# Transformer block with gated linear recurrence, windowed attention and feed-forward network

A Trainium2 kernel in raw Bass, and a series of changes to it. Each change is traced through the code, then its result is given.

The kernel keeps the activations in `xT` and computes an input projection, a gated linear recurrence, windowed attention, an output projection, a feed-forward loop, a gated side projection and a final norm. All weight matrices but `gate_w` arrive through a four-slot `stage` ring on the sync queue; the scalar engine, or for piece 1 the vector engine, makes the high `F32R` part, the vector engine or GPSIMD the low part, and `passes` multiplies the parts in three matmuls. Squares are taken on the scalar engine, summed by `add_square` and a ones matmul, rooted by `root` and inverted in place by `invert`. Buffers sit at fixed byte offsets and many share bytes: `gl`, `r_lru`, `prob`, `probT` and `bias` all lie in the 16 KB at `G`. Counting semaphores order every engine, with `dve_chain` and `link` ordering dependent vector instructions.

## The inputs

The reference program's inputs, by name, type and shape:

~~~text
x: float32 [1, 1024, 1024]
p: float32 [1, 1, 1024, 256]
g_mix: float32 [1, 1024]
w_in: float32 [1, 1024, 1792]
w_conv: float32 [1, 4, 512]
b_conv: float32 [1, 512]
w_lru_a: float32 [1, 8, 64, 64]
b_lru_a: float32 [1, 512]
w_lru_i: float32 [1, 8, 64, 64]
b_lru_i: float32 [1, 512]
lru_lambda: float32 [1, 512]
sinks: float32 [1, 8]
g_lru_out: float32 [1, 512]
g_attn_out: float32 [1, 512]
w_out: float32 [1, 1024, 1024]
g_ffn: float32 [1, 1024]
w_ff1: float32 [1, 1024, 4096]
w_ff2: float32 [1, 4096, 1024]
g_ple: float32 [1, 1024]
w_ple_gate: float32 [1, 1024, 1024]
w_ple_proj: float32 [1, 256, 1024]
g_final: float32 [1024]
~~~

## The kernel

This version passes the check below. Parts that the changes do not touch are left out, as marked.

~~~python
from contextlib import ExitStack
import numpy as np
import concourse.bass as bass
from concourse import mybir
F32 = mybir.dt.float32
F32R = mybir.dt.float32r
ALU = mybir.AluOpType
ACT = mybir.ActivationFunctionType
AX = mybir.AxisListType
P = 128
SEQ = 1024
D = 1024
KD = D // P
HALF = SEQ // 2
LRU = D // 2
LT = LRU // P
ATT = D // 2
HD = 64
NQ, NKV = 8, 2
CHUNK = 64
KVW = NKV * HD
IN_W = 2 * LRU + ATT + 2 * KVW
FF = 4 * D
PLE = 256
EPS = 1e-6
NEG_INF = -1e30
UNITS = SEQ // (2 * CHUNK)
PAD = CHUNK
PIECE = 2048
HP = PIECE // 2
QP = HP // 2
STAGES = 4
IN_PIECES = IN_W // 256
OUT_PIECES = 4
FF_BLOCK = 256
FF_BLOCKS = FF // FF_BLOCK
GATE_PIECES = D // 256
PARTS = ((0, HALF), (HALF, HALF // 2), (HALF + HALF // 2, HALF // 2))
LAST = len(PARTS) - 1
FF_FIRST = IN_PIECES + OUT_PIECES
GATE_FIRST = FF_FIRST + 2 * FF_BLOCKS
IN_GROUPS = 4 * IN_PIECES
L_GROUPS = 16
A_GROUPS = 16
L0 = IN_GROUPS
A0 = L0 + L_GROUPS
MAIN_GROUPS = A0 + A_GROUPS
IN_BANKS = 4
OUT_BANKS = 3
A_BANKS = (1, 2, 0, 3)
GATE_AT = [5, 9, 13, 17]
H_MIX, H_LRU, H_ATT, H_FFN, H_PLE = 0, 16, 24, 32, 48
SS_MIX, SS_LRU, SS_ATT, SS_FFN, SS_PLE, SS_FIN = 0, 2, 4, 6, 8, 10
SQ_TILES = [8, 8, 4, 4, 4, 4, 8, 8, 8, 8] + [KD] * len(PARTS)
SQ_BY = [sum(SQ_TILES[:n + 1]) for n in range(len(SQ_TILES))]
RING = 2
POOL_OUT, DVE_OUT = (6, 7), (0, 1, 2, 3, 4, 5)
OUT_AT = {14: ((0, 0), (1, 0)), 15: ((2, 0), (3, 0)), 16: ((4, 0),), 17: ((5, 0),), 18: ((6, 0),), 19: ((7, 0),),
          21: ((0, 1), (1, 1)), 22: ((2, 1), (3, 1), (4, 1)), 23: ((5, 1), (6, 1), (7, 1))}
LAST_STORES = (slice(0, 1), slice(1, 3), slice(6, 8), slice(3, 5), slice(5, 6))
RING_FREE = 2
VEC = {}
# ... lines 63 to 66 left out
NVEC = sum(v.stop - v.start for v in VEC.values())
def build(nc, x, p, vectors, gates_w, w_in, w_out, w_ff1, w_ff2, w_ple_gate, w_ple_proj, alibi, out):
    ctx = ExitStack()
    with ctx:
        KB = 1024
        base = -(-(nc.sbuf_base) // 32) * 32
        def at(name, offset, shape, dt=F32):
            return nc.alloc_sbuf_tensor_at(name, shape, dt, offset=base + offset)
        def sem(name):
            return ctx.enter_context(nc.semaphore(name))
        XT, HH, HL, WH, WL, ST = 0, 32 * KB, 64 * KB, 96 * KB, 112 * KB, 128 * KB
        T, Y, G, Q = 144 * KB, 160 * KB, 176 * KB, 192 * KB
        KV = 208 * KB
        xT = at("xT", XT, [P, KD, SEQ])
        h_hi = at("h_hi", HH, [P, KD, SEQ], F32R)
        h_lo = at("h_lo", HL, [P, KD, SEQ], F32R)
        w_hi = at("w_hi", WH, [P, 2, PIECE], F32R)
        w_lo = at("w_lo", WL, [P, 2, PIECE], F32R)
        stage = at("stage", ST, [P, STAGES, HP])
        gate_w = at("gate_w", Q, [P, 2, LT, P])
        sq = at("sq", T, [P, RING, HALF])
        acc = at("acc", T + 4 * KB, [P, SEQ])
        lru_r = at("lru_r", T, [P, SEQ])
        lru_i = at("lru_i", T + 4 * KB, [P, SEQ])
        lru_u = at("lru_u", T + 8 * KB, [P, SEQ])
        lru_x = at("lru_x", T + 12 * KB, [P, SEQ])
        yl = at("yl", Y, [P, LT, SEQ])
        gl = at("gl", G, [P, LT, SEQ])
        r_lru = at("r_lru", G + 12 * KB, [P, SEQ])
        qT = at("qT", Q, [P, SEQ // CHUNK, LT, CHUNK])
        kT = at("kT", KV, [P, PAD + SEQ])
        vT = at("vT", KV + 4 * (PAD + SEQ), [P, PAD + SEQ])
        v_win = at("v_win", T + 8 * KB, [P, SEQ // CHUNK, P])
        prob = at("prob", G, [P, 2, 1024])
        probT = at("probT", G + 8 * KB, [P, 1024])
        bias = at("bias", G + 12 * KB, [P, 512])
        scaled = at("scaled", T + 8 * KB, [P, 2, HALF])
        r_ffn = at("r_ffn", KV, [P, SEQ])
        u_hi = at("u_hi", Y, [P, 2, SEQ], F32R)
        u_lo = at("u_lo", Y + 8 * KB, [P, 2, SEQ], F32R)
        relu = at("relu", G, [P, 2, HALF])
        usq = at("usq", G + 4 * KB, [P, 2, HALF])
        pT = at("pT", G + 8 * KB, [P, 2, SEQ])
        pT_hi = at("pT_hi", T, [P, 2, SEQ], F32R)
        pT_lo = at("pT_lo", T + 8 * KB, [P, 2, SEQ], F32R)
        pw_hi = at("pw_hi", Q, [P, PIECE], F32R)
        pw_lo = at("pw_lo", Q + 8 * KB, [P, PIECE], F32R)
# ... lines 114 to 117 left out
        o_ring = at("o_ring", Y, [P, KD, HALF])
        at_byte = KV + 2 * 4 * (PAD + SEQ)
        small = {}
        for name, shape in (("r_mix", [P, SEQ]), ("ident", [P, P]), ("ones", [P, P]), ("vec", [P, NVEC]),
                            ("nsink", [P, 8]), ("eps", [P, 1]),
                            ("lam", [P, 6, LT]), ("nmax", [P, 2, 8]), ("smax", [P, 2, 8]),
                            ("esink", [P, 2, 8]), ("den", [P, 2, 8])):
            small[name] = at(name, at_byte, shape)
            at_byte += -(-4 * int(np.prod(shape[1:])) // 32) * 32
        r_mix, ident, ones, vec = (small[n] for n in ("r_mix", "ident", "ones", "vec"))
        nsink, eps, lam = (small[n] for n in ("nsink", "eps", "lam"))
        nmax, smax, esink, den = (small[n] for n in ("nmax", "smax", "esink", "den"))
        (v_mix, v_conv, v_bconv, v_ba, v_bi, v_lam, v_lru, v_att, v_ffn, v_ple, v_fin, sink) = (
            vec[:, VEC[n]] for n in VEC)
        c_tanh, c_exp = lam[:, 4, :], lam[:, 5, :]
        bank = [ctx.enter_context(nc.psum_tensor(f"bank{i}", [P, HALF], F32)) for i in range(8)]
        x_in = [sem(f"x_in{i}") for i in range(8)]
        stage_in = [sem(f"stage_in{i}") for i in range(STAGES)]
        vec_in, gatew_in, bias_in, p_in = sem("vec_in"), sem("gatew_in"), sem("bias_in"), sem("p_in")
        first_w_in, first_x_in, last_done = sem("first_w_in"), sem("first_x_in"), sem("last_done")
        first_high, first_low = sem("first_high"), sem("first_low")
        out_ready = [sem(f"out_ready{k}") for k in range(KD)]
        out_done = [sem(f"out_done{pair}") for pair in range(KD // 2)]
        consts, w_split, sq_used, p_ready, pool_chain = (
            sem(n) for n in ("consts", "w_split", "sq_used", "p_ready", "pool_chain"))
        main_done, gates_done, ss_done, vt_done, s_done, pt_done, o_done, ff1_done, ff2_done, gate_done, ple_done = (
            sem(n) for n in ("main_done", "gates_done", "ss_done", "vt_done", "s_done", "pt_done", "o_done",
                             "ff1_done", "ff2_done", "gate_done", "ple_done"))
        w_high, h_high, sq_done, rms_done, lam_exp, gates_sig, lru_tanh, lru_exp, lru_root = (
            sem(n) for n in ("w_high", "h_high", "sq_done", "rms_done", "lam_exp", "gates_sig", "lru_tanh",
                             "lru_exp", "lru_root"))
        gelu_done, vt_read, exp_done, pt0_read, u_high, pp_high, gate_sig, x_scaled = (
            sem(n) for n in ("gelu_done", "vt_read", "exp_done", "pt0_read", "u_high", "pp_high", "gate_sig",
                             "x_scaled"))
        dve_chain, lam_abs, lam_ready, h_ready, main_free, conv_done, lru_m2, state_done = (
            sem(n) for n in ("dve_chain", "lam_abs", "lam_ready", "h_ready", "main_free", "conv_done", "lru_m2",
                             "state_done"))
        y_done, y_normed, s_read, max_done, den_done, pt1_read, o_read, pads_ready = (
# ... lines 156 to 160 left out
        def half(hf):
            return slice(hf * HALF, (hf + 1) * HALF)
        def ffn_number(k, hf):
            return H_FFN + 8 * (k // 4) + 4 * hf + k % 4
        def q_tile(j, hf):
            return qT[:, hf * 8:(hf + 1) * 8, j, :]
        def by_chunk(ap):
            return ap.rearrange("p (c q) -> p c q", q=CHUNK)
        def slot(n):
            return (n - (n > GATE_FIRST)) % 2
# ... lines 171 to 182 left out
        def piece_free(eng, n):
            if n < IN_PIECES:
                eng.wait_ge(main_done, 4 * (n + 1))
            else:
                eng.wait_ge(main_done, IN_GROUPS + 8 * (n - IN_PIECES + 1))
        def tokens(part):
            return slice(PARTS[part][0], sum(PARTS[part]))
        def span(n):
            return (half(n % 2), HALF) if n < SS_FIN else (tokens(n - SS_FIN), PARTS[n - SS_FIN][1])
        def ring_tile(ring, q):
            return ring[:, q % RING, :] if q < SQ_BY[SS_FIN] else ring[:, q % RING, 0:PARTS[LAST][1]]
        def result(k, part):
            first, width = PARTS[part]
            return o_ring[:, k, first % HALF:first % HALF + width]
        def add_square(eng, n, i, ring, total):
            q = SQ_BY[n] - SQ_TILES[n] + i
            if n >= 2 and i == 0:
                eng.wait_ge(ss_done, n - 1)
            eng.wait_ge(sq_done, q + 1)
            if q >= 1:
                eng.wait_ge(sq_used, q)
            dst, src = total[:, span(n)[0]], ring_tile(ring, q)
            if i == 0:
                eng.tensor_copy(dst, src).then_inc(sq_used, 1)
            else:
                eng.tensor_tensor(dst, dst, src, ALU.add).then_inc(sq_used, 1)
        block = ctx.enter_context(nc.Block())
        @block.sync
        def _(sp):
            def load_x(i):
                hf, k = i // 4, 2 * (i % 4)
                sp.dma_start(xT[:, k:k + 2, half(hf)], x.rearrange("(k p) t -> p k t", p=P)[:, k:k + 2, half(hf)]
                             ).then_inc(x_in[i], 16)
            def load_half(s, src):
                if s >= STAGES:
                    sp.wait_ge(w_split, s - STAGES + 1)
                sp.dma_start(stage[:, s % STAGES, :], src).then_inc(stage_in[s % STAGES], 16)
            def load_piece(n, w, i):
                for h in range(2):
                    load_half(2 * n + h, w[i, h])
            sp.dma_start(stage[:, 0, 0:QP], w_in[0, 0, :, 0:QP]).then_inc(first_w_in, 16)
            sp.dma_start(vec[:, :], vectors).then_inc(vec_in, 16)
            sp.dma_start(xT[:, 0, half(0)], x[0:P, half(0)]).then_inc(first_x_in, 16)
            sp.dma_start(stage[:, 0, QP:HP], w_in[0, 0, :, QP:HP]).then_inc(stage_in[0], 16)
            sp.dma_start(xT[:, 1, half(0)], x[P:2 * P, half(0)]).then_inc(x_in[0], 16)
            load_x(1)
            load_half(1, w_in[0, 1])
            load_x(2)
            for i in range(3, 8):
                load_x(i)
            for n in range(1, IN_PIECES):
                load_piece(n, w_in, n)
                if n == 1:
                    sp.dma_start(gate_w[:, :, :, :], gates_w).then_inc(gatew_in, 16)
            load_piece(IN_PIECES, w_out, 0)
            sp.wait_ge(y_normed, LT)
            sp.dma_start(bias[:, :], alibi).then_inc(bias_in, 16)
            for i in range(1, OUT_PIECES):
                load_piece(IN_PIECES + i, w_out, i)
            with sp.Fori(0, FF_BLOCKS) as b:
                for i in range(4):
                    s0 = 2 * FF_FIRST + i
                    sp.wait_ge(w_split, 4 * b + (s0 - STAGES + 1))
                    sp.dma_start(stage[:, s0 % STAGES, :], (w_ff1 if i < 2 else w_ff2)[b, i % 2]
                                 ).then_inc(stage_in[s0 % STAGES], 16)
            for i in range(1 + GATE_PIECES * len(PARTS)):
                if i == 1:
                    load_piece(GATE_FIRST + i, w_ple_proj, 0)
# ... lines 251 to 253 left out
            for part in range(LAST):
                for pair in range(KD // 2):
                    k = 2 * pair
                    sp.wait_ge(out_ready[k], part + 1)
                    sp.wait_ge(out_ready[k + 1], part + 1)
                    sp.dma_start(out_tiles[:, k:k + 2, tokens(part)], result(slice(k, k + 2), part)
                                 ).then_inc(out_done[pair], 16)
            for run in LAST_STORES:
                for k in range(run.start, run.stop):
                    sp.wait_ge(out_ready[k], LAST + 1)
                sp.dma_start(out_tiles[:, run, tokens(LAST)], result(run, LAST)).then_inc(last_done, 16)
            for pair in range(KD // 2):
                sp.wait_ge(out_done[pair], 16 * LAST)
            sp.wait_ge(last_done, 16 * len(LAST_STORES))
        @block.gpsimd
        def _(pool):
            pool.memset(ident[:, :], 0.0).then_inc(pool_chain, 1)
            pool.memset(ones[:, :], 1.0).then_inc(consts, 1)
            pool.memset(eps[:, :], EPS).then_inc(consts, 1)
            pool.wait_ge(pool_chain, 1)
            pool.affine_select(out=ident[:, :], in_=ident[:, :], compare_op=ALU.not_equal, fill=1.0,
                               base=0, pattern=[[-1, P]], channel_multiplier=1).then_inc(consts, 1)
            def low(s, dst=None):
                n = s // 2
                pool.wait_ge(w_high, s + 1)
                o = (s % 2) * HP
                lo, hi = (w_lo[:, slot(n), o:o + HP], w_hi[:, slot(n), o:o + HP]) if dst is None else dst
                pool.tensor_tensor(lo, stage[:, s % STAGES, :], hi, ALU.subtract).then_inc(w_split, 1)
            def sums(n, ring, total):
                for i in range(SQ_TILES[n]):
                    add_square(pool, n, i, ring, total)
            def probs(u):
                pool.wait_ge(den_done, u + 1)
                e = prob[:, u % 2, :].rearrange("p (b k) -> p b k", k=P)
                pool.tensor_tensor(e, e, den[:, u % 2, :].unsqueeze(2).to_broadcast([P, 8, P]),
                                   ALU.mult).then_inc(p_ready, 1)
            pool.wait_ge(w_split, 1)
            low(1)
            for i in range(2, KD):
                add_square(pool, SS_MIX + 1, i, sq, acc)
            for n in range(2, IN_PIECES):
                low(2 * n)
                low(2 * n + 1)
                if n == 5:
                    sums(SS_LRU, sq, acc)
                    sums(SS_LRU + 1, sq, acc)
            low(2 * 7)
            low(2 * 7 + 1)
            probs(0)
            probs(1)
            low(2 * 8)
            low(2 * 8 + 1)
            for p_ in range(8):
                if p_ == 4:
                    low(2 * 9)
                    low(2 * 9 + 1)
# ... lines 310 to 317 left out
            with pool.Fori(0, FF_BLOCKS) as b:
                for i in range(4):
                    s0 = 2 * FF_FIRST + 2 + i
                    n0, o = s0 // 2, (s0 % 2) * HP
                    pool.wait_ge(w_high, 4 * b + (s0 + 1))
                    pool.tensor_tensor(w_lo[:, n0 % 2, o:o + HP], stage[:, s0 % STAGES, :],
                                       w_hi[:, n0 % 2, o:o + HP], ALU.subtract).then_inc(w_split, 1)
            sums(SS_PLE, sq2, acc2)
            s0 = 2 * (GATE_FIRST + 1)
# ... lines 327 to 338 left out
            add_square(pool, SS_FIN + LAST, KD - 2, sq2, acc2)
            pool.wait_ge(x_scaled, KD)
            pool.wait_ge(fin_ready, 1)
            for k in POOL_OUT:
                pool.wait_ge(out_done[k // 2], 16)
                pool.tensor_tensor(result(k, LAST), xT[:, k, tokens(LAST)], r_fin[:, tokens(LAST)], ALU.mult
                                   ).then_inc(out_ready[k], 1)
        @block.tensor
        def _(pe):
            def passes(o, whi, wlo, hh, hl, first, last):
                pe.matmul(o, whi, hh, start=first, stop=False)
                pe.matmul(o, whi, hl, start=False, stop=False)
                return pe.matmul(o, wlo, hh, start=False, stop=last)
# ... lines 352 to 371 left out
            def first_groups(hf):
                g = 2 * hf
                for k in range(KD):
# ... lines 375 to 379 left out
                    for m in range(2):
                        c = k * 256 + m * P
                        last = passes(bank[g + m][:, :], w_hi[:, 0, c:c + P], w_lo[:, 0, c:c + P],
                                      h_hi[:, k, half(hf)], h_lo[:, k, half(hf)], k == 0, k == KD - 1)
                        if k == KD - 1:
                            last.then_inc(main_done, 1)
            def sum_rows(n, total, b):
                pe.wait_ge(sq_used, SQ_BY[n])
                if n >= 1:
                    pe.wait_ge(rms_done, n)
                tok, width = span(n)
                pe.matmul(bank[b][:, 0:width], ones[:, :], total[:, tok], start=True, stop=True
                          ).then_inc(ss_done, 1)
            def gates(j):
                pe.wait_ge(gatew_in, 16)
                pe.wait_ge(conv_done, j + 1)
                for hf in range(2):
                    for i in range(2):
                        b = 4 + 2 * hf + i
                        if j >= 1:
                            pe.wait_ge(gates_sig, 4 * (j - 1) + 2 * hf + i + 1)
                        else:
                            pe.wait_ge(rms_done, SS_MIX + 2)
                        pe.matmul(bank[b][:, :], gate_w[:, i, j, :], lru_x[:, half(hf)], start=True, stop=True
                                  ).then_inc(gates_done, 1)
            def turn_v(i):
                pe.wait_ge(main_free, 4 * 4 + 4)
                pe.wait_ge(pads_ready, 2)
                if i >= 2:
                    pe.wait_ge(vt_read, i - 1)
                else:
                    pe.wait_ge(gates_sig, 16)
                for c in range(4 * i, 4 * i + 4):
                    last = pe.transpose(bank[6 + i % 2][:, (c % 4) * P:(c % 4 + 1) * P],
                                        vT[:, c * CHUNK:c * CHUNK + P], ident[:, :])
                last.then_inc(vt_done, 1)
            def scores(u):
                pe.wait_ge(main_free, IN_GROUPS - (0 if u >= UNITS // 2 else 2))
                for g in range(NKV):
                    if u >= 1:
                        pe.wait_ge(s_read, 2 * (u - 1) + g + 1)
                    else:
                        pe.wait_ge(rms_done, SS_LRU + 2)
                    r = slice(g * HD, (g + 1) * HD)
                    for cp in range(2):
# ... lines 425 to 583 left out
        def _(act):
            def high(s, dst=None):
                n = s // 2
                act.wait_ge(stage_in[s % STAGES], stage_count(s))
                o = (s % 2) * HP
                hi = w_hi[:, slot(n), o:o + HP] if dst is None else dst
                act.activation(hi, stage[:, s % STAGES, :], ACT.Copy).then_inc(w_high, 1)
            def stage_count(s):
                return 16 * (s // STAGES + 1)
            def split_high(i, src, scale, k, hf):
                dst = h_hi[:, k, half(hf)]
                if H_ATT <= i < H_FFN:
                    dst = by_chunk(dst)
                if scale is None:
                    act.activation(dst, src, ACT.Copy).then_inc(h_high, 1)
                else:
                    act.activation(dst, src, ACT.Copy, scale=scale).then_inc(h_high, 1)
            def square(q, ring, src):
                if q >= RING:
                    act.wait_ge(sq_used, q - RING + 1)
                dst = ring_tile(ring, q)
                if SQ_BY[SS_LRU + 1] <= q < SQ_BY[SS_ATT + 1]:
                    dst = by_chunk(dst)
                act.activation(dst, src, ACT.Square).then_inc(sq_done, 1)
            def root(n, b, dst, width):
                act.wait_ge(ss_done, n + 1)
                tok, cols = span(n)
                act.activation(dst[:, tok], bank[b][:, 0:cols], ACT.Sqrt, bias=eps[:, 0:1],
                               scale=1.0 / width).then_inc(rms_done, 1)
            act.wait_ge(consts, 3)
            act.activation(lam[:, 2, :], ones[:, 0:LT], ACT.Square)
            act.wait_ge(first_w_in, 16)
            act.activation(w_hi[:, 0, 0:QP], stage[:, 0, 0:QP], ACT.Copy).then_inc(first_high, 1)
            act.wait_ge(vec_in, 16)
            act.wait_ge(first_x_in, 16)
            for hf in range(2):
                for k in range(KD):
# ... lines 621 to 623 left out
                    square(KD * hf + k, sq, xT[:, k, half(hf)])
                    if hf == 0 and k == 0:
                        act.wait_ge(stage_in[0], 16)
                        act.activation(w_hi[:, 0, QP:HP], stage[:, 0, QP:HP], ACT.Copy).then_inc(w_high, 1)
                    if hf == 0 and k == 2:
                        high(1)
                    if hf == 1 and k == 3:
                        root(SS_MIX, 7, r_mix, D)
            root(SS_MIX + 1, 7, r_mix, D)
            act.wait_ge(w_high, 4)
            act.wait_ge(lam_abs, 1)
            act.activation(lam[:, 1, :], lam[:, 0, :], ACT.Exp, scale=-1.0).then_inc(lam_exp, 1)
            def lru_gates(j):
                if j >= 1:
                    act.wait_ge(state_done, j)
                for hf in range(2):
                    for i, (dst, bv) in enumerate(((lru_r, v_ba), (lru_i, v_bi))):
                        act.wait_ge(gates_done, 4 * j + 2 * hf + i + 1)
                        act.activation(dst[:, half(hf)], bank[4 + 2 * hf + i][:, :], ACT.Sigmoid,
                                       bias=bv[:, j:j + 1]).then_inc(gates_sig, 1)
                act.wait_ge(lam_ready, 1)
                act.wait_ge(gates_sig, 4 * j + 4)
                act.activation(lru_u[:, :], lru_r[:, :], ACT.Tanh, scale=c_tanh[:, j:j + 1]).then_inc(lru_tanh, 1)
                act.wait_ge(lru_tanh, j + 1)
                act.activation(lru_r[:, :], lru_r[:, :], ACT.Exp, scale=c_exp[:, j:j + 1]).then_inc(lru_exp, 1)
            for g in range(IN_GROUPS):
                P_, r = g // 4, g % 4
                if r == 0 and P_ >= 1:
                    n = P_ + 1
                    piece_free(act, n - 2)
                    high(2 * n)
                    high(2 * n + 1)
                if g in GATE_AT:
                    lru_gates(GATE_AT.index(g))
                if g - 1 in GATE_AT:
                    j = GATE_AT.index(g - 1)
                    act.wait_ge(lru_m2, j + 1)
                    act.activation(lru_u[:, :], lru_u[:, :], ACT.Sqrt).then_inc(lru_root, 1)
                if g in (15, 18):
                    for j in (2 * (g == 18), 2 * (g == 18) + 1):
                        act.wait_ge(main_free, 12 if g == 15 else 16)
                        act.activation(gl[:, j, :], gl[:, j, :], ACT.Gelu_apprx_tanh).then_inc(gelu_done, 1)
                if g in (20, 21):
                    hf = g - 20
                    act.wait_ge(state_done, LT)
                    for j in range(LT):
                        act.wait_ge(y_done, j + 1)
                        square(SQ_BY[SS_LRU + hf] - 4 + j, sq, yl[:, j, half(hf)])
                if g in (22, 23):
                    root(SS_LRU + g - 22, 5, r_lru, LRU)
                if 21 <= g < 25:
                    i = g - 21
                    act.wait_ge(vt_done, i + 1)
                    act.wait_ge(state_done, LT)
                    act.activation(v_win[:, 4 * i:4 * i + 4, :], bank[6 + i % 2][:, :].rearrange(
                        "p (c d) -> p c d", d=P), ACT.Copy).then_inc(vt_read, 1)
            def exps(u):
                act.wait_ge(max_done, u + 1)
                for i in range(8):
                    e = prob[:, u % 2, i * P:(i + 1) * P]
                    act.activation(e, e, ACT.Exp, bias=nmax[:, u % 2, i:i + 1],
                                   accum_out=den[:, u % 2, i:i + 1]).then_inc(exp_done, 1)
                act.activation(esink[:, u % 2, :], smax[:, u % 2, :], ACT.Exp).then_inc(exp_done, 1)
            def lru_high(hf):
                act.wait_ge(main_done, IN_GROUPS - 2 + 2 * hf)
                for j in range(LT):
                    act.wait_ge(y_normed, 4 * hf + j + 1)
                    split_high(H_LRU + 4 * hf + j, yl[:, j, half(hf)], None, j, hf)
            lru_high(0)
            exps(0)
            exps(1)
            lru_high(1)
            piece_free(act, 6)
            high(2 * 8)
            high(2 * 8 + 1)
            for u in range(UNITS):
                act.wait_ge(pt_done, 2 * u + 1)
                if u >= 1:
                    act.wait_ge(o_done, u)
                act.activation(probT[:, 0:512], bank[6][:, :], ACT.Copy).then_inc(pt0_read, 1)
                if u == 4:
                    piece_free(act, 7)
                    high(2 * 9)
                    high(2 * 9 + 1)
# ... lines 708 to 724 left out
            def ffn_high(k, hf):
                act.wait_ge(main_free, A0 + 8 * (k // 4) + 4 * hf + k % 4 + 1)
                if k == 0:
                    act.wait_ge(main_done, A0)
                if k == 4:
                    act.wait_ge(main_done, MAIN_GROUPS - 4 + 4 * hf)
                split_high(ffn_number(k, hf), xT[:, k, half(hf)], v_ffn[:, k:k + 1], k, hf)
            def ffn_square(k, hf):
                act.wait_ge(main_free, A0 + 8 * (k // 4) + 4 * hf + k % 4 + 1)
                square(SQ_BY[SS_FFN + hf] - 8 + k, sq, xT[:, k, half(hf)])
# ... lines 735 to 751 left out
            def ff_high(b, i):
                s0 = 2 * FF_FIRST + 2 + i
                n0, o = s0 // 2, (s0 % 2) * HP
                act.wait_ge(stage_in[s0 % STAGES], 16 * b + stage_count(s0))
                act.activation(w_hi[:, n0 % 2, o:o + HP], stage[:, s0 % STAGES, :], ACT.Copy).then_inc(w_high, 1)
            def ff_block(b, first):
                act.wait_ge(y_added, 16 * b + 4)
# ... lines 759 to 770 left out
            for i in range(4):
                k, hf = i % 2, i // 2
                act.activation(pT_hi[:, k, half(hf)], pT[:, k, half(hf)], ACT.Copy).then_inc(pp_high, 1)
            with act.Fori(1, FF_BLOCKS) as b:
                ff_block(b, False)
            def ple_high(hf):
                for k in range(KD):
                    act.wait_ge(y_added, 4 + 16 * (FF_BLOCKS - 1) + KD * hf + k + 1)
                    split_high(H_PLE + KD * hf + k, xT[:, k, half(hf)], v_ple[:, k:k + 1], k, hf)
                    square(SQ_BY[SS_PLE + hf] - 8 + k, sq2, xT[:, k, half(hf)])
            def project_high():
                s0 = 2 * (GATE_FIRST + 1)
                for s in (s0, s0 + 1):
                    high(s, pw_hi[:, (s % 2) * HP:(s % 2 + 1) * HP])
            def gate_high(n):
                high(2 * n)
                high(2 * n + 1)
# ... lines 788 to 793 left out
            def sigmoid(q):
                act.wait_ge(gate_scaled, q + 1)
                g = gt[:, q % 2, 0:PARTS[q // KD][1]]
                act.activation(g, g, ACT.Sigmoid).then_inc(gate_sig, 1)
            def final_square(q):
                act.wait_ge(x_gated, 2 * (q + 1))
                square(SQ_BY[SS_FIN - 1] + q, sq2, xT[:, q % KD, tokens(q // KD)])
            def final_scale(k):
                act.wait_ge(sq_done, SQ_BY[SS_FIN + LAST - 1] + k + 1)
                x_k = xT[:, k, tokens(LAST)]
                act.activation(x_k, x_k, ACT.Copy, scale=v_fin[:, k:k + 1]).then_inc(x_scaled, 1)
            for q in range(len(PARTS) * KD):
                sigmoid(q)
# ... lines 807 to 822 left out
        def _(dve):
            chained = [0]
            def link(ins):
                chained[0] += 1
                ins.then_inc(dve_chain, 1)
                dve.wait_ge(dve_chain, chained[0])
            def split_low(i, src, scale, k, hf):
                dve.wait_ge(h_high, i + 1)
                o, hi = h_lo[:, k, half(hf)], h_hi[:, k, half(hf)]
                if H_ATT <= i < H_FFN:
                    o, hi = by_chunk(o), by_chunk(hi)
                if scale is None:
                    dve.tensor_tensor(o, src, hi, ALU.subtract).then_inc(h_ready, 1)
                else:
                    dve.scalar_tensor_tensor(out=o, in0=src, scalar=scale, in1=hi, op0=ALU.mult,
                                             op1=ALU.subtract).then_inc(h_ready, 1)
            def invert(n, dst):
                dve.wait_ge(rms_done, n + 1)
                link(dve.reciprocal(dst[:, span(n)[0]], dst[:, span(n)[0]]))
            def evac(g):
                n, hf, m = g // 4, (g % 4) // 2, g % 2
                dve.wait_ge(main_done, g + 1)
                if n < 2:
                    dst = yl[:, 2 * n + m, half(hf)]
                elif n < 4:
                    dst = gl[:, 2 * (n - 2) + m, half(hf)]
                elif n == 4:
                    dst = (kT, vT)[m][:, PAD + hf * HALF:PAD + (hf + 1) * HALF]
                else:
                    dst = q_tile(2 * (n - 5) + m, hf)
                src, r = main_bank(g)[0][:, :], r_mix[:, half(hf)]
                if n >= 5:
                    src, r = by_chunk(src), by_chunk(r)
                dve.tensor_tensor(dst, src, r, ALU.mult).then_inc(main_free, 1)
# ... lines 857 to 873 left out
            def conv(j):
# ... lines 875 to 879 left out
                for s in (1, 2, 3):
# ... lines 881 to 886 left out
                    else:
                        ins.then_inc(conv_done, 1)
            def decays(j):
                dve.wait_ge(lru_exp, j + 1)
# ... lines 891 to 895 left out
                dve.tensor_scalar(lru_u[:, :], lru_u[:, :], 1e-34, None, ALU.max).then_inc(lru_m2, 1)
                dve.wait_ge(conv_done, j + 1)
                link(dve.tensor_tensor(lru_x[:, :], lru_i[:, :], lru_x[:, :], ALU.mult))
            def states(j):
                dve.wait_ge(lru_root, j + 1)
                link(dve.tensor_tensor(lru_x[:, :], lru_x[:, :], lru_u[:, :], ALU.mult))
                dve.tensor_tensor_scan(yl[:, j, :], lru_r[:, :], lru_x[:, :], 0.0, ALU.mult, ALU.add
                                       ).then_inc(state_done, 1)
            dve.memset(kT[:, 0:PAD], 0.0).then_inc(pads_ready, 1)
            dve.memset(vT[:, 0:PAD], 0.0).then_inc(pads_ready, 1)
            dve.wait_ge(first_high, 1)
            dve.tensor_tensor(w_lo[:, 0, 0:QP], stage[:, 0, 0:QP], w_hi[:, 0, 0:QP], ALU.subtract
# ... lines 908 to 919 left out
            for k in range(KD):
# ... lines 921 to 923 left out
                if k in (2, 3):
# ... lines 925 to 929 left out
                    dve.wait_ge(w_high, k + 1)
                    dve.tensor_tensor(w_k[1], stage[:, k, :], w_k[0], ALU.subtract).then_inc(w_split, 1)
                if k == 7:
                    invert(SS_MIX, r_mix)
            evac(0)
            evac(1)
            invert(SS_MIX + 1, r_mix)
            evac(2)
            evac(3)
            conv(0)
            decay()
            def multiply_y(j):
                dve.wait_ge(gelu_done, j + 1)
                dve.wait_ge(state_done, j + 1)
                dve.tensor_tensor(yl[:, j, :], yl[:, j, :], gl[:, j, :], ALU.mult).then_inc(y_done, 1)
            def norm_y(hf):
                for j in range(LT):
                    dve.wait_ge(sq_done, SQ_BY[SS_LRU + hf] - 3 + j)
                    dve.scalar_tensor_tensor(out=yl[:, j, half(hf)], in0=yl[:, j, half(hf)],
                                             scalar=v_lru[:, j:j + 1], in1=r_lru[:, half(hf)],
                                             op0=ALU.mult, op1=ALU.mult).then_inc(y_normed, 1)
            def low_y(hf):
                for j in range(LT):
                    dve.wait_ge(y_normed, 4 * hf + j + 1)
                    split_low(H_LRU + 4 * hf + j, yl[:, j, half(hf)], None, j, hf)
            def softmax_front(u):
                if u >= 2:
                    dve.wait_ge(pt_done, 2 * (u - 1))
                s = prob[:, u % 2, :]
                for g in range(NKV):
                    dve.wait_ge(s_done, 2 * u + g + 1)
                    dve.scalar_tensor_tensor(
                        out=s[:, g * 512:(g + 1) * 512].rearrange("p (c k) -> p c k", c=2),
                        in0=bank[4 + g][:, :].rearrange("p (c k) -> p c k", c=2), scalar=HD ** -0.5,
                        in1=bias[:, g * 256:(g + 1) * 256].unsqueeze(1).to_broadcast([P, 2, 256]),
                        op0=ALU.mult, op1=ALU.add).then_inc(s_read, 1)
                dve.wait_ge(s_read, 2 * u + 2)
                blocks = s.rearrange("p (b k) -> p b k", k=P)
                if u == 0:
                    for g in range(NKV):
                        link(dve.memset(s[:, g * 512:g * 512 + 256].rearrange("p (a k) -> p a k", a=2)[:, :, 0:PAD],
                                        NEG_INF))
                nm, sm = nmax[:, u % 2, :], smax[:, u % 2, :]
                link(dve.tensor_reduce(nm, blocks, AX.X, ALU.max))
                link(dve.scalar_tensor_tensor(out=nm, in0=nm, scalar=-1.0, in1=nsink[:, :], op0=ALU.mult,
                                              op1=ALU.min))
                dve.tensor_tensor(sm, sink, nm, ALU.add).then_inc(max_done, 1)
            def softmax_sum(u):
                dve.wait_ge(exp_done, 9 * (u + 1))
                d = den[:, u % 2, :]
                link(dve.tensor_tensor(d, d, esink[:, u % 2, :], ALU.add))
                dve.reciprocal(d, d).then_inc(den_done, 1)
            def read_o(u):
                dve.wait_ge(o_done, u + 1)
                dve.tensor_copy(qT[:, 2 * u:2 * u + 2, :, :],
                                bank[3][:, :].rearrange("p (c j q) -> p c j q", c=2, q=CHUNK)).then_inc(o_read, 1)
            def add_l(g):
                n, hf, m = g // 8, (g % 8) // 4, g % 4
                dve.wait_ge(main_done, L0 + g + 1)
                dst = xT[:, 4 * n + m, half(hf)]
                dve.tensor_tensor(dst, main_bank(L0 + g)[0][:, :], dst, ALU.add).then_inc(main_free, 1)
            for g in range(4, IN_GROUPS - 2):
                if g + 1 in GATE_AT[1:]:
                    conv(GATE_AT.index(g + 1))
                evac(g)
                if g - 1 in GATE_AT:
                    decays(GATE_AT.index(g - 1))
                if g - 2 in GATE_AT:
                    states(GATE_AT.index(g - 2))
                if g == 17:
                    multiply_y(0)
                    multiply_y(1)
                if g == 20:
                    multiply_y(2)
                    multiply_y(3)
                if g == 24:
                    invert(SS_LRU, r_lru)
                    norm_y(0)
            low_y(0)
            dve.wait_ge(bias_in, 16)
            dve.wait_ge(y_done, LT)
            softmax_front(0)
            invert(SS_LRU + 1, r_lru)
            softmax_sum(0)
            softmax_front(1)
            norm_y(1)
            evac(IN_GROUPS - 2)
            evac(IN_GROUPS - 1)
            low_y(1)
            for u in range(UNITS):
                if u >= 1:
                    read_o(u - 1)
                if u + 1 < UNITS:
                    softmax_sum(u + 1)
                add_l(2 * u)
                dve.wait_ge(pt_done, 2 * u + 2)
                if u >= 1:
                    dve.wait_ge(o_done, u)
                dve.tensor_copy(probT[:, 512:1024], bank[7][:, :]).then_inc(pt1_read, 1)
                if u + 2 < UNITS:
                    softmax_front(u + 2)
# ... lines 1031 to 1039 left out
            def add_a(g):
                n, hf, m = g // 8, (g % 8) // 4, g % 4
                dve.wait_ge(main_done, A0 + g + 1)
                s = scaled[:, g % 2, :]
                link(dve.tensor_tensor(s, main_bank(A0 + g)[0][:, :], r_mix[:, half(hf)], ALU.mult))
                dst = xT[:, 4 * n + m, half(hf)]
                dve.tensor_tensor(dst, dst, s, ALU.add).then_inc(main_free, 1)
            def ffn_low(k, hf):
                split_low(ffn_number(k, hf), xT[:, k, half(hf)], v_ffn[:, k:k + 1], k, hf)
# ... lines 1049 to 1068 left out
            def hidden(b, j):
# ... lines 1070 to 1081 left out
                dve.tensor_tensor(u_lo[:, m, half(hf)], usq[:, j % 2, :], u_hi[:, m, half(hf)],
                                  ALU.subtract).then_inc(u_ready, 1)
            def add_ff(b, q):
                hf, m = q // KD, q % KD
                dve.wait_ge(ff2_done, 16 * b + (q + 1))
                dst = xT[:, m, half(hf)]
                dve.tensor_tensor(dst, bank[4 + q % 4][:, :], dst, ALU.add).then_inc(y_added, 1)
            for j in range(4):
                if j == 2:
                    invert(SS_FFN + 1, r_ffn)
                hidden(0, j)
            for q in range(16):
                add_ff(0, q)
                if q >= 12:
# ... lines 1096 to 1098 left out
                    dve.tensor_tensor(pT_lo[:, k, half(hf)], pT[:, k, half(hf)], pT_hi[:, k, half(hf)],
                                      ALU.subtract).then_inc(pp_ready, 1)
            with dve.Fori(1, FF_BLOCKS - 1) as b:
                for j in range(4):
# ... lines 1103 to 1113 left out
            def gate_scale(q):
                part, width = q // KD, PARTS[q // KD][1]
                dve.wait_ge(gate_done, q + 1)
                if q >= 2:
                    dve.wait_ge(x_gated, 2 * (q - 1))
                dve.tensor_tensor(gt[:, q % 2, 0:width], bank[q % 2][:, 0:width], r_mix[:, tokens(part)], ALU.mult
                                  ).then_inc(gate_scaled, 1)
            def gate_add(q):
                width, x_q = PARTS[q // KD][1], xT[:, q % KD, tokens(q // KD)]
                g = gt[:, q % 2, 0:width]
                dve.wait_ge(gate_sig, q + 1)
                dve.wait_ge(ple_done, q + 1)
                dve.tensor_tensor(g, bank[2 + q % 2][:, 0:width], g, ALU.mult).then_inc(x_gated, 1)
                dve.wait_ge(x_gated, 2 * q + 1)
                dve.tensor_tensor(x_q, x_q, g, ALU.add).then_inc(x_gated, 1)
            def out_tile(k, part):
                if part > 0:
                    dve.wait_ge(out_done[k // 2], 16)
                dve.scalar_tensor_tensor(out=result(k, part), in0=xT[:, k, tokens(part)], scalar=v_fin[:, k:k + 1],
                                         in1=r_fin[:, tokens(part)], op0=ALU.mult, op1=ALU.mult
                                         ).then_inc(out_ready[k], 1)
# ... lines 1135 to 1156 left out
def kernel(**inputs):
# ... lines 1158 to 1160 left out
    def pieces(w, kt):
        rows, cols = w.shape
        c = PIECE // kt
        w = w.reshape(rows // (kt * P), 2, kt // 2, P, cols // c, c)
        return np.ascontiguousarray(w.transpose(0, 4, 1, 3, 2, 5).reshape(-1, 2, P, HP))
# ... lines 1166 to 1194 left out
    dist = np.abs(CHUNK + np.tile(np.arange(CHUNK), 2)[:, None] - np.arange(2 * CHUNK)[None, :])
# ... lines 1196 to 1198 left out
    args = {n: nc.dram_tensor(f"in_{n}", a.shape, mybir.dt.from_np(a.dtype), kind="ExternalInput").ap()
            for n, a in arrays.items()}
    out = nc.dram_tensor("out_x", (D, SEQ), F32, kind="ExternalOutput").ap()
# ... lines 1202 to 1205 left out
~~~

## The check

Each version is built for the chip and then run in the instruction-level simulator with its race detector on. The run must end, and the outputs must be finite and agree with the reference within bounds. A version can fail by a data race (a PSUM bank conflict among them), a semaphore race, a deadlock, NaN or inf, wrong values, a read of memory that it has not written, or a refusal by the build. The simulator fills memory that was never written with NaN and refuses most reads of bytes that still belong to an earlier tile.

## Change 1, to the kernel above

~~~diff
--- before.py
+++ after.py
@@ -92,7 +92,7 @@
         lru_x = at("lru_x", T + 12 * KB, [P, SEQ])
         yl = at("yl", Y, [P, LT, SEQ])
         gl = at("gl", G, [P, LT, SEQ])
-        r_lru = at("r_lru", G + 12 * KB, [P, SEQ])
+        r_lru = at("r_lru", G + 4 * KB, [P, SEQ])
         qT = at("qT", Q, [P, SEQ // CHUNK, LT, CHUNK])
         kT = at("kT", KV, [P, PAD + SEQ])
         vT = at("vT", KV + 4 * (PAD + SEQ), [P, PAD + SEQ])
@@ -691,8 +691,8 @@
                     split_high(H_LRU + 4 * hf + j, yl[:, j, half(hf)], None, j, hf)
             lru_high(0)
             exps(0)
+            lru_high(1)
             exps(1)
-            lru_high(1)
             piece_free(act, 6)
             high(2 * 8)
             high(2 * 8 + 1)
@@ -1003,7 +1003,6 @@
                     multiply_y(2)
                     multiply_y(3)
                 if g == 24:
-                    invert(SS_LRU, r_lru)
                     norm_y(0)
             low_y(0)
             dve.wait_ge(bias_in, 16)
~~~

The change moves `r_lru` to `G + 4 * KB`, puts `lru_high(1)` ahead of `exps(1)`, and removes `invert(SS_LRU, r_lru)` before `norm_y(0)`. Two things are to be checked: whether `softmax_front(1)` writes `prob[:, 1, :]` only after `norm_y(1)` has read `r_lru`, and whether `r_lru[:, half(0)]` holds the reciprocal root when `norm_y(0)` reads it.

`prob` is `[P, 2, 1024]` at `G`, so `prob[:, 1, :]` fills `G + 4 KB` to `G + 8 KB`, the very bytes of the moved `r_lru`. The vector engine's order is `softmax_front(0)`, `invert(SS_LRU + 1, r_lru)`, `softmax_sum(0)`, `softmax_front(1)`, `norm_y(1)`. In `softmax_front(1)` the pass with `g` 1 writes `s[:, 512:1024]`, bytes `G + 6 KB` to `G + 8 KB`, which are `r_lru[:, half(1)]`, and the function then waits `s_read` for 4, so the scores have landed.

Putting `lru_high(1)` ahead of `exps(1)` moves only scalar-engine work. `norm_y(1)` still follows, and its `in1=r_lru[:, half(1)]` reads bytes that now belong to `prob`. The simulator refuses that read; a chip would scale `yl` by attention scores.

The second place is also at fault: `norm_y` here takes no reciprocal, and with `invert(SS_LRU, r_lru)` gone none is taken for half 0. That fault executes earlier but spoils only values, which are compared after the run; the refused read stops the run before that.

Verdict: it reads memory that it has not written, or goes out of bounds.

Result: the version read memory that it had not written, or went out of bounds.

~~~text
RuntimeError: Attempt to read data for sbuf tensor r_lru_64 (id: 21) accessed memory that's potentially conflicting with
  - prob_69 (line 74, 
~~~

## Change 2, to the kernel above

~~~diff
--- before.py
+++ after.py
@@ -92,7 +92,7 @@
         lru_x = at("lru_x", T + 12 * KB, [P, SEQ])
         yl = at("yl", Y, [P, LT, SEQ])
         gl = at("gl", G, [P, LT, SEQ])
-        r_lru = at("r_lru", G + 12 * KB, [P, SEQ])
+        r_lru = at("r_lru", G + 4 * KB, [P, SEQ])
         qT = at("qT", Q, [P, SEQ // CHUNK, LT, CHUNK])
         kT = at("kT", KV, [P, PAD + SEQ])
         vT = at("vT", KV + 4 * (PAD + SEQ), [P, PAD + SEQ])
@@ -235,7 +235,7 @@
                 if n == 1:
                     sp.dma_start(gate_w[:, :, :, :], gates_w).then_inc(gatew_in, 16)
             load_piece(IN_PIECES, w_out, 0)
-            sp.wait_ge(y_normed, LT)
+            sp.wait_ge(y_done, LT)
             sp.dma_start(bias[:, :], alibi).then_inc(bias_in, 16)
             for i in range(1, OUT_PIECES):
                 load_piece(IN_PIECES + i, w_out, i)
@@ -691,8 +691,8 @@
                     split_high(H_LRU + 4 * hf + j, yl[:, j, half(hf)], None, j, hf)
             lru_high(0)
             exps(0)
+            lru_high(1)
             exps(1)
-            lru_high(1)
             piece_free(act, 6)
             high(2 * 8)
             high(2 * 8 + 1)
@@ -943,6 +943,7 @@
                 dve.wait_ge(state_done, j + 1)
                 dve.tensor_tensor(yl[:, j, :], yl[:, j, :], gl[:, j, :], ALU.mult).then_inc(y_done, 1)
             def norm_y(hf):
+                invert(SS_LRU + hf, r_lru)
                 for j in range(LT):
                     dve.wait_ge(sq_done, SQ_BY[SS_LRU + hf] - 3 + j)
                     dve.scalar_tensor_tensor(out=yl[:, j, half(hf)], in0=yl[:, j, half(hf)],
@@ -1003,16 +1004,14 @@
                     multiply_y(2)
                     multiply_y(3)
                 if g == 24:
-                    invert(SS_LRU, r_lru)
                     norm_y(0)
             low_y(0)
             dve.wait_ge(bias_in, 16)
             dve.wait_ge(y_done, LT)
             softmax_front(0)
-            invert(SS_LRU + 1, r_lru)
+            norm_y(1)
             softmax_sum(0)
             softmax_front(1)
-            norm_y(1)
             evac(IN_GROUPS - 2)
             evac(IN_GROUPS - 1)
             low_y(1)
~~~

The change moves `r_lru` to `G + 4 * KB`, gates the `bias` load on `y_done`, inverts inside `norm_y`, and runs `norm_y(1)` and `lru_high(1)` earlier. Two things are to be checked: whether every access to `r_lru` falls between the last read of `gl[:, 1, :]` and `softmax_front(1)`'s write of `prob[:, 1, :]`, and whether `y_done` at `LT` covers every earlier use of the bytes `bias` overwrites.

`gl[:, 1, :]`, `r_lru` and `prob[:, 1, :]` all occupy `G + 4 KB` to `G + 8 KB`. `multiply_y(1)` is the last reader of `gl[:, 1, :]` and raises `y_done` to 2. The scalar engine waits `y_done` up to 4 at groups 20 and 21, before `root` first writes `r_lru` at group 22. Each half is inverted once, inside `norm_y`, behind `rms_done` 3 or 4 and a `link`. `norm_y(1)` now precedes `softmax_sum(0)`, whose own `link` waits for an instruction issued after it; the Trainium skill, "PSUM — Partial Sum Buffer", states that the VectorE queue is strict FIFO. So `softmax_front(1)` writes after the last read.

`lru_high(1)` needs `y_normed` 5 to 8. `norm_y(1)` supplies them from `rms_done` 4 and `sq_done` 24, both raised by the scalar engine before `lru_high(0)`. It also waits `main_done` for 28, as before; `exps(1)`, now behind it, raises counts that `softmax_sum(1)` takes up after `low_y(1)`, which needs `lru_high(1)` in either order.

`bias` takes `G + 12 KB` to `G + 14 KB`, formerly the first half of `gl[:, 3, :]`. `evac` fills that tile, the `Gelu_apprx_tanh` pass rewrites it, and `multiply_y(3)` waits `gelu_done` 4, reads it and raises `y_done` to 4. `r_lru` has left those bytes, so `y_done` at `LT` covers them.

Verdict: it passes the check.

Result: the version passed the check.

## Change 3, on top of change 2

~~~diff
--- before.py
+++ after.py
@@ -92,7 +92,7 @@
         lru_x = at("lru_x", T + 12 * KB, [P, SEQ])
         yl = at("yl", Y, [P, LT, SEQ])
         gl = at("gl", G, [P, LT, SEQ])
-        r_lru = at("r_lru", G + 4 * KB, [P, SEQ])
+        r_lru = at("r_lru", G + 12 * KB, [P, SEQ])
         qT = at("qT", Q, [P, SEQ // CHUNK, LT, CHUNK])
         kT = at("kT", KV, [P, PAD + SEQ])
         vT = at("vT", KV + 4 * (PAD + SEQ), [P, PAD + SEQ])
~~~

The change returns `r_lru` from `G + 4 * KB` to `G + 12 * KB` and keeps the `bias` load's wait on `y_done`. Two things are to be checked: whether `r_lru[:, half(1)]` shares no bytes with `bias` or `probT` until `norm_y(1)` has read it, and whether the `bias` load starts only after `norm_y(0)` has last read `r_lru[:, half(0)]`.

`r_lru` at `G + 12 KB` runs to `G + 16 KB`, with `half(1)` from `G + 14 KB` on. `bias` is `[P, 512]`, so it ends at `G + 14 KB`, and `probT` covers `G + 8 KB` to `G + 12 KB`. Half 1 shares bytes with neither, so the first place holds.

`r_lru[:, half(0)]` is exactly the 2 KB of `bias`. The load now stands behind `sp.wait_ge(y_done, LT)`, and `multiply_y(3)` raises `y_done` to 4 in the vector loop at `g == 20`. `root` writes half 0 at group 22 on the scalar engine, waiting `ss_done` for 3, and `norm_y(0)` reads it at `g == 24`. The count 4 thus precedes both uses.

`bias_in` is waited for on the vector engine, after `low_y(0)`, and `root` waits on `ss_done`. The Trainium skill, "DMA: Bandwidth & Descriptors", gives the completion semaphore as the ordering an author has. The transfer into `bias` and the `root` write are therefore unordered writes of the same bytes: either roots stand in for the bias, or the bias replaces the roots.

Verdict: it fails with a data race.

Result: the version failed with a data race.

~~~text
RaceCondition: Single-core race (core 0)
WRITE(r_lru_64) without proper synchronization with prior op WRITE(bias_71) that updates bias_in to 16, but this WRITE only waited on bias_in >= 0. The prior op is SDMA packets on HWDGE queue of SP (qSPDynamicHW) engines 0,1,2,3,4,5,6,7,8,9,10,11,12,13,14,15 (#28 on engine 0).
Prior Instruction I-143 :  SP DMACopy wait:S[y_done]>=4 out=[dt.float32@bias_71_set:[[512, 128], [1, 512]]] in=[dt.float32@in_alibi_set:[[512, 128], [1, 512]]] queue=qSPDynamicHW mode=Copy oob_is_err=True cce_op=AluOpType.bypass single_packet=False ant_dge_precooked=True  update:S[bias_in]+=16
[cut]
~~~

## Change 4, on top of change 2

~~~diff
--- before.py
+++ after.py
@@ -691,8 +691,8 @@
                     split_high(H_LRU + 4 * hf + j, yl[:, j, half(hf)], None, j, hf)
             lru_high(0)
             exps(0)
+            exps(1)
             lru_high(1)
-            exps(1)
             piece_free(act, 6)
             high(2 * 8)
             high(2 * 8 + 1)
@@ -943,7 +943,6 @@
                 dve.wait_ge(state_done, j + 1)
                 dve.tensor_tensor(yl[:, j, :], yl[:, j, :], gl[:, j, :], ALU.mult).then_inc(y_done, 1)
             def norm_y(hf):
-                invert(SS_LRU + hf, r_lru)
                 for j in range(LT):
                     dve.wait_ge(sq_done, SQ_BY[SS_LRU + hf] - 3 + j)
                     dve.scalar_tensor_tensor(out=yl[:, j, half(hf)], in0=yl[:, j, half(hf)],
@@ -1004,6 +1003,7 @@
                     multiply_y(2)
                     multiply_y(3)
                 if g == 24:
+                    invert(SS_LRU, r_lru)
                     norm_y(0)
             low_y(0)
             dve.wait_ge(bias_in, 16)
~~~

The change puts `exps(1)` back ahead of `lru_high(1)`, removes the `invert` inside `norm_y`, and calls `invert(SS_LRU, r_lru)` before `norm_y(0)`. Two things are to be checked: whether each half of `r_lru` has been inverted exactly once when `norm_y` reads it, and whether `exps(1)` can get `max_done` without anything that `lru_high(1)` has yet to supply.

In the version it starts from, both halves of `r_lru` are inverted by the line `invert(SS_LRU + hf, r_lru)` at the head of `norm_y`. This change deletes that line and adds `invert(SS_LRU, r_lru)` at `g == 24`, which covers `span(2)`, that is `half(0)`. Half 0 is inverted once, behind `rms_done` 3. For half 1 the sequence is now `softmax_front(0)`, `norm_y(1)`, `softmax_sum(0)`, and `norm_y(1)` starts straight with its multiplies.

The `root` write of half 1 is nevertheless ordered before that read: `scores(0)` waits `rms_done` for `SS_LRU + 2`, which is 4, and `softmax_front(0)` waits `s_done` for 1 and 2. So `norm_y(1)` reads a finished but uninverted root, and `yl[:, j, half(1)]` is multiplied where it should be divided.

`exps(1)` needs `max_done` 2 from `softmax_front(1)`. That follows `softmax_sum(0)`, which waits `exp_done` for 9 from `exps(0)`, earlier on the scalar queue. `lru_high(1)` feeds `low_y(1)`, which stands after `softmax_front(1)`, so that order closes no circle. The second 512 tokens come out wrong.

Verdict: it gives wrong values.

Result: the version gave wrong values.

~~~text
output 0 (1, 1024, 1024): relative error 3.086e-01 (under 2e-2 is asked for); farthest at (0, 936, 256): -3.1644365787506104 for -0.38749372959136963
~~~

## Change 5, on top of change 2

~~~diff
--- before.py
+++ after.py
@@ -83,7 +83,11 @@
         w_hi = at("w_hi", WH, [P, 2, PIECE], F32R)
         w_lo = at("w_lo", WL, [P, 2, PIECE], F32R)
         stage = at("stage", ST, [P, STAGES, HP])
-        gate_w = at("gate_w", Q, [P, 2, LT, P])
+        gate_w = at("gate_w", KV + 4 * PAD, [P, 2, LT, P])
+        gw_hi = at("gw_hi", Q, [P, 2, LT, P], F32R)
+        gw_lo = at("gw_lo", Q + 4 * KB, [P, 2, LT, P], F32R)
+        gx_hi = at("gx_hi", Q + 8 * KB, [P, SEQ], F32R)
+        gx_lo = at("gx_lo", Q + 12 * KB, [P, SEQ], F32R)
         sq = at("sq", T, [P, RING, HALF])
         acc = at("acc", T + 4 * KB, [P, SEQ])
         lru_r = at("lru_r", T, [P, SEQ])
@@ -133,6 +137,7 @@
         bank = [ctx.enter_context(nc.psum_tensor(f"bank{i}", [P, HALF], F32)) for i in range(8)]
         x_in = [sem(f"x_in{i}") for i in range(8)]
         stage_in = [sem(f"stage_in{i}") for i in range(STAGES)]
+        gw_high, gw_split, gx_high, gx_low = (sem(n) for n in ("gw_high", "gw_split", "gx_high", "gx_low"))
         vec_in, gatew_in, bias_in, p_in = sem("vec_in"), sem("gatew_in"), sem("bias_in"), sem("p_in")
         first_w_in, first_x_in, last_done = sem("first_w_in"), sem("first_x_in"), sem("last_done")
         first_high, first_low = sem("first_high"), sem("first_low")
@@ -291,9 +296,21 @@
             low(1)
             for i in range(2, KD):
                 add_square(pool, SS_MIX + 1, i, sq, acc)
+            pool.wait_ge(gw_high, 1)
+            pool.tensor_tensor(gw_lo[:, :, :, :], gate_w[:, :, :, :], gw_hi[:, :, :, :], ALU.subtract
+                               ).then_inc(gw_split, 1)
+            def gate_input_low(j):
+                if j >= 1:
+                    pool.wait_ge(gates_done, 4 * j)
+                for hf in range(2):
+                    pool.wait_ge(gx_high, 2 * j + hf + 1)
+                    pool.tensor_tensor(gx_lo[:, half(hf)], lru_x[:, half(hf)], gx_hi[:, half(hf)], ALU.subtract
+                                       ).then_inc(gx_low, 1)
             for n in range(2, IN_PIECES):
                 low(2 * n)
                 low(2 * n + 1)
+                if n - 2 < LT:
+                    gate_input_low(n - 2)
                 if n == 5:
                     sums(SS_LRU, sq, acc)
                     sums(SS_LRU + 1, sq, acc)
@@ -391,17 +408,17 @@
                 pe.matmul(bank[b][:, 0:width], ones[:, :], total[:, tok], start=True, stop=True
                           ).then_inc(ss_done, 1)
             def gates(j):
-                pe.wait_ge(gatew_in, 16)
-                pe.wait_ge(conv_done, j + 1)
+                pe.wait_ge(gw_split, 1)
                 for hf in range(2):
+                    pe.wait_ge(gx_low, 2 * j + hf + 1)
                     for i in range(2):
                         b = 4 + 2 * hf + i
                         if j >= 1:
                             pe.wait_ge(gates_sig, 4 * (j - 1) + 2 * hf + i + 1)
                         else:
                             pe.wait_ge(rms_done, SS_MIX + 2)
-                        pe.matmul(bank[b][:, :], gate_w[:, i, j, :], lru_x[:, half(hf)], start=True, stop=True
-                                  ).then_inc(gates_done, 1)
+                        passes(bank[b][:, :], gw_hi[:, i, j, :], gw_lo[:, i, j, :], gx_hi[:, half(hf)],
+                               gx_lo[:, half(hf)], True, True).then_inc(gates_done, 1)
             def turn_v(i):
                 pe.wait_ge(main_free, 4 * 4 + 4)
                 pe.wait_ge(pads_ready, 2)
@@ -633,6 +650,12 @@
             act.wait_ge(w_high, 4)
             act.wait_ge(lam_abs, 1)
             act.activation(lam[:, 1, :], lam[:, 0, :], ACT.Exp, scale=-1.0).then_inc(lam_exp, 1)
+            act.wait_ge(gatew_in, 16)
+            act.activation(gw_hi[:, :, :, :], gate_w[:, :, :, :], ACT.Copy).then_inc(gw_high, 1)
+            def gate_input_high(j):
+                act.wait_ge(conv_done, j + 1)
+                for hf in range(2):
+                    act.activation(gx_hi[:, half(hf)], lru_x[:, half(hf)], ACT.Copy).then_inc(gx_high, 1)
             def lru_gates(j):
                 if j >= 1:
                     act.wait_ge(state_done, j)
@@ -654,6 +677,7 @@
                     high(2 * n)
                     high(2 * n + 1)
                 if g in GATE_AT:
+                    gate_input_high(GATE_AT.index(g))
                     lru_gates(GATE_AT.index(g))
                 if g - 1 in GATE_AT:
                     j = GATE_AT.index(g - 1)
~~~

The change splits the gate weights and `lru_x` into high and low `F32R` parts, runs the gate matmuls through `passes`, and moves `gate_w` into the bytes of `kT`. Two things are to be checked: whether both reads of `gate_w` finish before `evac` writes `kT`, and whether the waits on `gx_high`, `gx_low` and `gates_done` form no cycle with the `low` and `high` calls around them.

`gate_w` takes 4096 bytes from `KV + 256`, exactly `kT[:, PAD:]`; the pad `memset` ends at `KV + 256`. Its readers are the scalar copy into `gw_hi` and the GPSIMD subtract into `gw_lo`, which waits `gw_high` and raises `gw_split`. `gates(0)` waits `gw_split`, `lru_gates(0)` waits `gates_done` 1 to 4 and ends in `lru_exp` 1, and `decays(0)` waits for that at vector step 6. `evac(16)`, the first write of `kT[:, PAD:]`, comes ten steps later.

On the scalar queue, piece `n` gets its `high` calls at group `4 * (n - 1)`, and `gate_input_high(n - 2)` comes one group later, since `GATE_AT[j]` is `4 * j + 5`. GPSIMD runs `low(2 * n)`, `low(2 * n + 1)`, then `gate_input_low(n - 2)`: the same order, so neither queue waits on work behind the other. The `high` calls of piece `n` wait `main_done` for `4 * (n - 1)`; `evac(4 * n - 5)` waits for the same count ahead of `conv(n - 2)`, so the tensor queue, where `gates(n - 2)` used to wait `conv_done`, already reaches that count first. `gate_input_low(j)` waits `gates_done` for `4 * j`, and `gates(j - 1)` needs `gx_low` up to `2 * j`, raised by the call before.

`gx_hi` is rewritten only after `lru_gates(j - 1)` has seen `gates_done` at `4 * j`, and `decays(3)` at step 18 waits `lru_exp` 4, so `evac(20)` overwrites `Q` after the last gate matmul.

Verdict: it passes the check.

Result: the version passed the check.

## Change 6, to the kernel above

~~~diff
--- before.py
+++ after.py
@@ -83,7 +83,11 @@
         w_hi = at("w_hi", WH, [P, 2, PIECE], F32R)
         w_lo = at("w_lo", WL, [P, 2, PIECE], F32R)
         stage = at("stage", ST, [P, STAGES, HP])
-        gate_w = at("gate_w", Q, [P, 2, LT, P])
+        gate_w = at("gate_w", KV + 4 * PAD, [P, 2, LT, P])
+        gw_hi = at("gw_hi", Q, [P, 2, LT, P], F32R)
+        gw_lo = at("gw_lo", Q + 4 * KB, [P, 2, LT, P], F32R)
+        gx_hi = at("gx_hi", Q + 8 * KB, [P, SEQ], F32R)
+        gx_lo = at("gx_lo", Q + 12 * KB, [P, SEQ], F32R)
         sq = at("sq", T, [P, RING, HALF])
         acc = at("acc", T + 4 * KB, [P, SEQ])
         lru_r = at("lru_r", T, [P, SEQ])
~~~

The change moves `gate_w` from `Q` to `KV + 4 * PAD` and declares `gw_hi`, `gw_lo`, `gx_hi` and `gx_lo` over `Q`, with no instruction altered. Two things are to be checked: whether the `gate_w` load and the `memset` of `kT[:, 0:PAD]` touch disjoint bytes, and whether `gates(3)` has read `gate_w` before `evac` writes `kT` over it.

`KV + 4 * PAD` is `KV + 256`. `gate_w` holds 2 × 4 × 128 floats, 4096 bytes, and ends at `KV + 4352`, while `kT[:, 0:PAD]` is the 256 bytes below it. The load and the `memset` are disjoint. But `gate_w[:, 0, :, :]` now coincides with `kT[:, PAD:PAD + HALF]`, and `gate_w[:, 1, :, :]` with the half above.

The matmuls still read `gate_w` directly, so the last ones are in `gates(3)`, which waits `conv_done` for 4. At `g = 16` the vector engine runs `conv(3)`, because 17 is in `GATE_AT`, and then `evac(16)`, whose destination is `kT` for half 0. `evac(16)` waits `main_done` for 17, a count of projection groups 0 to 16, while the scalar loop pairs gate 3 with group 17 through `GATE_AT[3]` and `gates` raises `gates_done`.

The vector engine takes up the outcome of `gates(3)` through `lru_exp` 4 in `decays(3)`, called after `evac(18)`. So `conv_done` 4 releases the reader while the next vector step overwrites `gate_w[:, 0, 3, :]`. Read and write are unordered, and the gates can be computed from key values.

Verdict: it fails with a data race.

Result: the version failed with a data race.

~~~text
RaceCondition: Single-core race (core 0)
READ(gate_w_55) without proper synchronization with prior op WRITE(kT_70) which is DVE instruction #108, but this READ is only synchronized with DVE instructions through #107.
Prior Instruction I-4511 : DVE TensorTensor wait:S[main_done]>=17 out=[dt.float32@kT_70_set+64:[[1088, 128], [1, 512]]] in=[dt.float32@bank0_set:[[512, 128], [1, 512]], dt.float32@r_mix_92_set:[[1024, 128], [1, 512]]] op=AluOpType.mult  update:S[main_free]++1
Current Instruction I-1164 :  PE Matmult wait:S[gates_sig]>=9 out=[dt.float32@bank4_set:[[512, 128], [1, 512]]] in=[dt.float32@lru_x_65_set:[[1024, 128], [1, 512]], dt.float32@gate_w_55_set+384:[[1024, 128], [1, 128]]] start_tensor_calc=True stop_tensor_calc=True tile_size=(128, 128) tile_position=(0, 0)  update:S[gates_done]++1
~~~

## Change 7, on top of change 5

~~~diff
--- before.py
+++ after.py
@@ -1028,14 +1028,16 @@
                     multiply_y(2)
                     multiply_y(3)
                 if g == 24:
+                    invert(SS_LRU, r_lru)
                     norm_y(0)
             low_y(0)
             dve.wait_ge(bias_in, 16)
             dve.wait_ge(y_done, LT)
             softmax_front(0)
-            norm_y(1)
+            invert(SS_LRU + 1, r_lru)
             softmax_sum(0)
             softmax_front(1)
+            norm_y(1)
             evac(IN_GROUPS - 2)
             evac(IN_GROUPS - 1)
             low_y(1)
~~~

The change adds `invert` calls for both halves of `r_lru` outside `norm_y`, which keeps its own, and moves `norm_y(1)` behind `softmax_front(1)`. Two things are to be checked: whether each half of `r_lru` holds the reciprocal root when `norm_y` multiplies by it, and whether `norm_y(1)` reads `r_lru` at `G + 4 * KB` before `softmax_front(1)` writes `prob[:, 1, :]`.

`norm_y` in the version it starts from already opens with `invert(SS_LRU + hf, r_lru)`. For half 0 the added `invert(SS_LRU, r_lru)` at `g == 24` takes 1/root and the inner call takes the reciprocal again, so `norm_y(0)` multiplies by the root. The links order this perfectly; it spoils values only, and those are compared after the run has ended.

For half 1 the vector order is now `invert(SS_LRU + 1, r_lru)`, `softmax_sum(0)`, `softmax_front(1)`, `norm_y(1)`. `r_lru` at `G + 4 * KB` is the same 4 KB as `prob[:, 1, :]`. The `g` 1 pass of `softmax_front(1)` writes `s[:, 512:1024]`, which is `r_lru[:, half(1)]`, and the wait on `s_read` for 4 lets it land.

`norm_y(1)` then starts with the in-place `dve.reciprocal` on `r_lru[:, half(1)]`, whose bytes belong to `prob`. The simulator refuses that read, so the run stops there, before any comparison could show the fault in half 0. On a chip the reciprocal would also overwrite the scores that `exps(1)` has yet to read, since `lru_high(1)` before it waits for `y_normed` 8.

Verdict: it reads memory that it has not written, or goes out of bounds.

Result: the version read memory that it had not written, or went out of bounds.

~~~text
RuntimeError: Attempt to read data for sbuf tensor r_lru_68 (id: 25) accessed memory that's potentially conflicting with
  - prob_73 (line 74, 
~~~
